# A change to a kernel

A Trainium2 kernel in raw Bass. Each change is traced through the code before it is run; then its result is given, and at the end why.

## The inputs

From the reference program:

~~~python
D_MODEL = 1024
BATCH = 1
SEQ = 1024
DEPTH = 1
DEC_BATCH = 1
DEC_SEQ = 32
PAST_LEN = 128
CHUNK = 64
PLE_DIM = 256
MIX_WIDTH = D_MODEL
CONV_CH = MIX_WIDTH // 2
POOL_CH = MIX_WIDTH - CONV_CH
CONV_K = 31
POOL_WINDOWS = (2, 4, 8, 16)
N_POOL_GROUPS = len(POOL_WINDOWS)
POOL_GROUP = POOL_CH // N_POOL_GROUPS
POOL_HIST = max(POOL_WINDOWS) - 1
IN_COLS = 2 * CONV_CH + POOL_CH
N_EXPERT_GROUPS = 4
EXPERTS_PER_GROUP = 8
N_EXPERTS = N_EXPERT_GROUPS * EXPERTS_PER_GROUP
TOP_K = 2
D_EXPERT = D_MODEL // 2
DISPATCH_BLOCK = 128
EPS = 1e-6
kernel_name = "hybrid_conv_pool_hmoe_stream_step"
~~~

The reference program's inputs, by name, type and shape:

~~~text
x_prompt: float32 [1, 1024, 1024]
x_sample: float32 [1, 32, 1024]
state_conv: float32 [1, 1, 30, 512]
state_pool: float32 [1, 1, 15, 512]
p_prompt: float32 [1, 1, 1024, 256]
p_sample: float32 [1, 1, 32, 256]
g_mix: float32 [1, 1024]
w_in: float32 [1, 1024, 1536]
w_dw: float32 [1, 31, 512]
b_dw: float32 [1, 512]
g_conv_ln: float32 [1, 512]
b_conv_ln: float32 [1, 512]
w_pw: float32 [1, 512, 512]
b_pw: float32 [1, 512]
w_pool: float32 [1, 4, 128, 128]
pool_scale: float32 [1, 512]
w_out: float32 [1, 1024, 1024]
g_ffn: float32 [1, 1024]
w_route_group: float32 [1, 1024, 4]
b_route_group: float32 [1, 4]
w_route_expert: float32 [1, 1024, 32]
b_route_expert: float32 [1, 32]
w_exp_gate: float32 [1, 32, 1024, 512]
w_exp_up: float32 [1, 32, 1024, 512]
w_exp_down: float32 [1, 32, 512, 1024]
g_ple: float32 [1, 1024]
w_ple_gate: float32 [1, 1024, 1024]
b_ple_gate: float32 [1, 1024]
w_ple_proj: float32 [1, 256, 1024]
g_final: float32 [1024]
~~~

## The kernel

This version passes the check below. Parts that the changes do not touch are left out, as marked.

~~~python
from contextlib import ExitStack
import concourse.bass as bass
from concourse import mybir
F32, F32R = mybir.dt.float32, mybir.dt.float32r
BF16, I32 = mybir.dt.bfloat16, mybir.dt.int32
ACT, ALU, AX = mybir.ActivationFunctionType, mybir.AluOpType, mybir.AxisListType
P = 128
D, SEQ, DEC, CH = 1024, 1024, 32, 512
PLE, TAPS, POOL_HIST, POOL_GROUPS = 256, 31, 15, 4
POOL_TAPS = 6
CONV_HIST = TAPS - 1
GROUPS, PER_GROUP, D_EXP = 4, 8, 512
# ... lines 13 to 37 left out
GATE, UP, DOWN = (0, 1), (2, 3), (4, 5)
def load_piece(eng, S, s, n, src):
    cols = D if s in DOWN else D_EXP
    eng.wait_ge(S.w_split[s], n + 1)
    eng.dma_start(S.w_raw[s].rearrange("p (k n) -> p k n", n=cols), src).then_inc(S.raw_loaded[s], 16)
def expert_piece(S, s, e):
    w = S.w_experts[s // 2]
    half = w.shape[2] // 2
    rows = slice((s % 2) * half, (s % 2 + 1) * half)
    return w[0, e, rows, :].rearrange("o (k p) n -> p (o k) n", p=P)
# ... lines 48 to 52 left out
def piece_lo(eng, S, n, s):
    eng.wait_ge(S.w_hi_ready[s], n + 1)
    eng.tensor_tensor(S.w_lo[s][:, :], S.w_raw[s], S.w_hi[s][:, :].bitcast(F32), ALU.subtract)\
       .then_inc(S.w_split[s], 1)
# ... lines 57 to 67 left out
def constants_and_norm(nc, S, x_prompt, x_sample, state_conv, state_pool, g_mix, w_dw, b_dw,
# ... lines 69 to 71 left out
    with ExitStack() as ctx:
# ... lines 73 to 86 left out
        of_batch = lambda b: slice(b * BATCH, (b + 1) * BATCH)
        tiles = lambda b: range(b * BATCH, (b + 1) * BATCH)
        with nc.Block() as block:
# ... lines 90 to 149 left out
            def _(dve):
# ... lines 151 to 158 left out
                def take_lo(b):
                    for t in tiles(b):
                        dve.wait_ge(hi_ready, t + 1)
                        cols = slice(t * P, (t + 1) * P)
# ... lines 163 to 192 left out
def in_projection_conv_pool(nc, S, w_pw, w_pool):
    A_PAD, U_PAD = CONV_HIST, POOL_HIST
    with ExitStack() as ctx:
# ... lines 196 to 215 left out
        with nc.Block() as block:
# ... lines 217 to 367 left out
            def _(pe):
                with pe.Fori(0, KC) as c:
                    for s, banks in ((0, a_bank), (1, g_bank), (2, u_bank)):
                        pe.wait_ge(w_split[s], c + 1)
                        for n in range(CHUNKS):
# ... lines 373 to 378 left out
                            cols = slice(n * CHUNK, (n + 1) * CHUNK)
# ... lines 380 to 387 left out
def mixer_outputs(nc, S, w_out):
    with ExitStack() as ctx:
# ... lines 390 to 401 left out
        cols = [slice(n * CHUNK, (n + 1) * CHUNK) for n in range(CHUNKS)]
# ... lines 403 to 521 left out
def out_projection(nc, S, x_prompt, x_sample, g_ffn, w_rg, w_re):
    HALF = KD // 2
    with ExitStack() as ctx:
# ... lines 525 to 538 left out
        with nc.Block() as block:
            @block.sync
            def _(sp):
# ... lines 542 to 555 left out
                for t in range(3):
                    tile(t)
                    for s in (2 * t, 2 * t + 1):
                        sp.sem_inc(S.w_split[s], 1)
                        load_piece(sp, S, s, 0, expert_piece(S, s, slice(0, 1)))
# ... lines 561 to 575 left out
            def _(act):
# ... lines 577 to 579 left out
                def take_hi(t, i):
                    ks = slice(i * HALF, (i + 1) * HALF)
# ... lines 582 to 606 left out
            def _(dve):
                def take_lo(t, i):
                    ks = slice(i * HALF, (i + 1) * HALF)
# ... lines 610 to 634 left out
                    take_lo(t + 1, 1)
                    norm(t)
                add(TILES - 1)
                norm(TILES - 1)
            @block.tensor
            def _(pe):
                def products(t):
                    pe.wait_ge(added, t + 1)
                    for i in range(2):
                        pe.wait_ge(lo_ready, t * 2 + (i + 1))
                        for k in range(i * HALF, (i + 1) * HALF):
                            for h in range(2):
                                half = slice(h * 512, (h + 1) * 512)
                                last = matmul3(pe, ps[h][:, :], o_hi[:, k, :], o_lo[:, k, :], S.wo_hi[:, k, half],
                                               S.wo_lo[:, k, half], k == 0, k == KD - 1)
                        last.then_inc(used, 1)
                def turn(t):
                    pe.wait_ge(h2_ready, t + 1)
                    for k in range(KD):
                        last = pe.transpose(ps_t[:, k, :], h2[:, k * P:(k + 1) * P], S.ident[:, :])
                    last.then_inc(turned, 1)
                def route(t):
                    pe.wait_ge(h2t_ready, t + 1)
                    for k in range(KD):
                        last = pe.matmul(S.ps_route[:, bass.ds(t, 1), :], h2_t[:, k, :], w_route[:, k, :],
                                         start=(k == 0), stop=(k == KD - 1))
                    last.then_inc(S.routed, 1)
                pe.sem_inc(turned, 1)
                products(0)
                products(1)
                turn(0)
                pe.wait_ge(route_loaded, 32)
                with pe.Fori(2, TILES) as t:
                    products(t)
                    route(t - 2)
                    turn(t - 1)
                route(TILES - 2)
                turn(TILES - 1)
                route(TILES - 1)
def routing(nc, S, b_rg, b_re):
    T, E, G, C8 = TILES, EXPERTS, GROUPS, PER_GROUP
    with ExitStack() as ctx:
        sb = lambda n, s, d=F32: ctx.enter_context(nc.sbuf_tensor(n, s, d))
        sem = lambda n: S.stack.enter_context(nc.semaphore(n))
        bias = sb("route_bias", [P, G + E])
        lg = sb("logits", [P, T, G + E])
        idx = sb("iota_experts", [P, E])
        valid = sb("valid_rows", [P, T])
        first_row = sb("first_rows", [P, 2, T])
        lane, tile_of = sb("iota_lanes", [P, P]), sb("tile_numbers", [P, 2, T])
        own_lane = sb("own_lane", [P, 1])
        at_row = sb("at_row", [P, 2 * T, P], BF16)
        at_item, token_parts = sb("at_item", [P, 2 * T, ITEMS], BF16), sb("token_parts", [P, 2 * T, 2, ITEMS], BF16)
        tri = sb("earlier", [P, P], BF16)
        ones_b = sb("ones_b", [P, P], BF16)
        best, gsel, gw = (sb(n, [P, T]) for n in ("best", "group", "group_weight"))
        g4, g4b = sb("group_work", [P, T, G]), sb("group_onehot", [P, T, G])
        e32, esel, e8, e8b = sb("e32", [P, T, G, C8]), sb("esel", [P, T, C8]), sb("e8", [P, T, C8]), sb("e8b", [P, T, C8])
        m1, m2 = sb("m1", [P, T]), sb("m2", [P, T])
        eid = sb("eid", [P, 2, T])
        oh = [sb(f"onehot{k}", [P, T, E]) for k in range(2)]
        ohs = sb("onehot_sum", [P, T, E], BF16)
        tot, base, rank = sb("tile_totals", [P, T, E]), sb("tile_base", [P, T + 1, E]), sb("rank", [P, T, E])
        t32 = sb("t32", [P, T, E])
        limit, further = sb("block_starts", [P, MAX_BLOCKS - 1]), sb("further_blocks", [P, E, MAX_BLOCKS - 1])
        tokens_low = sb("item_tokens_low", [P, ITEMS])
        over, cum, cum2 = sb("over", [P, E]), sb("cum", [P, E]), sb("cum2", [P, E])
        rk, osk, item, s18 = (sb(n, [P, 2, T]) for n in ("rk", "osk", "item", "s18"))
        blk, in_item = sb("rank_blocks", [P, 2, T]), sb("row_in_item", [P, 2, T])
        ended = sb("ended_experts", [P, ITEMS + 1, E])
        number, owner, n1 = sb("item_numbers", [P, ITEMS + 1]), sb("item_owners", [P, ITEMS + 1]), sb("n1", [P, 1])
        ps_rank = ctx.enter_context(nc.psum_tensor("ps_rank", [P, T, E], F32))
        ps_tot = ctx.enter_context(nc.psum_tensor("ps_tot", [P, T, E], F32))
        ps_items = ctx.enter_context(nc.psum_tensor("ps_items", [P, 2, ITEMS], F32))
        bias_loaded, made, exp_ready = sem("bias_loaded"), sem("tables_made"), sem("exp_ready")
        chain, to_exp, to_rank, ranked = sem("route_chain"), sem("to_exp"), sem("to_rank"), sem("ranked")
        to_place, placed = sem("to_place"), sem("placed")
        bc = lambda ap, shape: ap.to_broadcast(shape)
        with nc.Block() as block:
            @block.sync
            def _(sp):
                sp.dma_start(bias[:, 0:G], b_rg[0].partition_broadcast(P)).then_inc(bias_loaded, 16)
                sp.dma_start(bias[:, G:], b_re[0].partition_broadcast(P)).then_inc(bias_loaded, 16)
                for s in GATE + UP:
                    load_piece(sp, S, s, 1, expert_piece(S, s, slice(1, 2)))
                sp.wait_ge(S.y_cleared, 16 * (ITEMS - EXPERTS))
            @block.gpsimd
            def _(pool):
                pool.iota(idx[:, :], pattern=[[1, E]], base=0, channel_multiplier=0, allow_small_or_imprecise_dtypes=True)
                pool.iota(number[:, :], pattern=[[1, ITEMS + 1]], base=0, channel_multiplier=0,
                          allow_small_or_imprecise_dtypes=True)
                pool.iota(lane[:, :], pattern=[[1, P]], base=0, channel_multiplier=0, allow_small_or_imprecise_dtypes=True)
                pool.iota(limit[:, :], pattern=[[P, MAX_BLOCKS - 1]], base=P, channel_multiplier=0,
                          allow_small_or_imprecise_dtypes=True)
                pool.iota(own_lane[:, :], pattern=[[0, 1]], base=0, channel_multiplier=1,
                          allow_small_or_imprecise_dtypes=True)
                pool.iota(tile_of[:, :, :], pattern=[[0, 2], [1, T]], base=0, channel_multiplier=0,
                          allow_small_or_imprecise_dtypes=True)
                pool.memset(valid[:, :], 1.0)
                pool.memset(tri[:, :], 1.0)
                pool.memset(first_row[:, :, 0:T - 1], 0.0)
                pool.iota(first_row[:, :, T - 1], pattern=[[0, 2]], base=0, channel_multiplier=1,
                          allow_small_or_imprecise_dtypes=True)
                pool.memset(ones_b[:, :], 1.0).then_inc(made, 1)
                pool.wait_ge(made, 1)
                pool.affine_select(out=valid[:, T - 1:T], in_=valid[:, T - 1:T], compare_op=ALU.is_ge, fill=0.0,
                                   base=-GAP, pattern=[[0, 1]], channel_multiplier=1).then_inc(made, 1)
                pool.wait_ge(made, 2)
                pool.affine_select(out=valid[:, T - 1:T], in_=valid[:, T - 1:T], compare_op=ALU.is_ge, fill=0.0,
# ... lines 744 to 751 stand in the diff
            def _(act):
                for s in GATE + UP:
                    piece_hi(act, S, 0, s, None)
                act.wait_ge(to_exp, 1)
                act.activation(g4[:, :, :], g4[:, :, :], ACT.Exp).then_inc(exp_ready, 1)
                act.wait_ge(to_exp, 2)
                act.activation(m2[:, :], m2[:, :], ACT.Exp).then_inc(exp_ready, 1)
                for s in DOWN:
                    piece_hi(act, S, 0, s, None)
            @block.tensor
            def _(pe):
                pe.wait_ge(made, 3)
                pe.wait_ge(to_rank, 1)
                pe.matmul(ps_tot[:, :, :], ones_b[:, :], ohs[:, :, :], start=True, stop=True)
                pe.matmul(ps_rank[:, :, :], tri[:, :], ohs[:, :, :], start=True, stop=True).then_inc(ranked, 1)
                pe.wait_ge(to_place, 1)
                for a in range(2 * T):
                    last = pe.matmul(ps_items[:, :, :], at_row[:, a, :], token_parts[:, a, :, :],
                                     start=(a == 0), stop=(a == 2 * T - 1))
                last.then_inc(placed, 1)
            @block.vector
            def _(dve):
                links = [0]
                def step(ins):
                    links[0] += 1
                    ins.then_inc(chain, 1)
                    dve.wait_ge(chain, links[0])
                tt = lambda o, a, b, op: step(dve.tensor_tensor(o, a, b, op))
                ts = lambda o, a, s1, s2, o1, o2=None: step(
                    dve.tensor_scalar(o, a, s1, s2, o1) if o2 is None else dve.tensor_scalar(o, a, s1, s2, o1, o2))
                red = lambda o, a, op: step(dve.tensor_reduce(o, a, AX.X, op))
                def argfirst(out, values, best, n, work):
                    tt(work, values, bc(best.unsqueeze(2), [P, T, n]), ALU.is_equal)
                    step(dve.scalar_tensor_tensor(work, bc(idx[:, 0:n].unsqueeze(1), [P, T, n]), -float(E), work,
                                                  ALU.add, ALU.mult))
                    red(out, work, ALU.min)
                    ts(out, out, float(E), None, ALU.add)
                dve.wait_ge(made, 3)
                dve.wait_ge(bias_loaded, 32)
                dve.wait_ge(S.routed, T)
                tt(lg[:, :, :], S.ps_route[:, :, :], bc(bias[:, :].unsqueeze(1), [P, T, G + E]), ALU.add)
                red(best[:, :], lg[:, :, 0:G], ALU.max)
                argfirst(gsel[:, :], lg[:, :, 0:G], best[:, :], G, g4[:, :, :])
                tt(g4[:, :, :], lg[:, :, 0:G], bc(best[:, :].unsqueeze(2), [P, T, G]), ALU.subtract)
                dve.sem_inc(to_exp, 1)
                tt(g4b[:, :, :], bc(idx[:, 0:G].unsqueeze(1), [P, T, G]), bc(gsel[:, :].unsqueeze(2), [P, T, G]), ALU.is_equal)
                tt(e32[:, :, :, :], lg[:, :, G:].rearrange("p t (g e) -> p t g e", g=G),
                   bc(g4b[:, :, :].unsqueeze(3), [P, T, G, C8]), ALU.mult)
                tt(esel[:, :, :], e32[:, :, 0, :], e32[:, :, 1, :], ALU.add)
                tt(esel[:, :, :], esel[:, :, :], e32[:, :, 2, :], ALU.add)
                tt(esel[:, :, :], esel[:, :, :], e32[:, :, 3, :], ALU.add)
                red(m1[:, :], esel[:, :, :], ALU.max)
                argfirst(eid[:, 0, :], esel[:, :, :], m1[:, :], C8, e8[:, :, :])
                tt(e8[:, :, :], bc(idx[:, 0:C8].unsqueeze(1), [P, T, C8]), bc(eid[:, 0, :].unsqueeze(2), [P, T, C8]),
                   ALU.is_equal)
                step(dve.scalar_tensor_tensor(e8b[:, :, :], e8[:, :, :], -1e30, esel[:, :, :], ALU.mult, ALU.add))
                red(m2[:, :], e8b[:, :, :], ALU.max)
                argfirst(eid[:, 1, :], e8b[:, :, :], m2[:, :], C8, e8[:, :, :])
                tt(m2[:, :], m2[:, :], m1[:, :], ALU.subtract)
                dve.sem_inc(to_exp, 1)
                for k in range(2):
                    step(dve.scalar_tensor_tensor(eid[:, k, :], gsel[:, :], float(C8), eid[:, k, :], ALU.mult, ALU.add))
                    step(dve.scalar_tensor_tensor(eid[:, k, :], eid[:, k, :], 1.0, valid[:, :], ALU.add, ALU.mult))
                    ts(eid[:, k, :], eid[:, k, :], -1.0, None, ALU.add)
                    tt(oh[k][:, :, :], bc(idx[:, :].unsqueeze(1), [P, T, E]), bc(eid[:, k, :].unsqueeze(2), [P, T, E]),
                       ALU.is_equal)
                tt(ohs[:, :, :], oh[0][:, :, :], oh[1][:, :, :], ALU.add)
                dve.sem_inc(to_rank, 1)
                dve.wait_ge(ranked, 1)
                step(dve.tensor_copy(tot[:, :, :], ps_tot[:, :, :]))
                step(dve.memset(base[:, 0, :], 0.0))
                for t in range(T):
                    tt(base[:, t + 1, :], base[:, t, :], tot[:, t, :], ALU.add)
                tt(rank[:, :, :], ps_rank[:, :, :], base[:, 0:T, :], ALU.add)
                for k in range(2):
                    tt(t32[:, :, :], oh[k][:, :, :], rank[:, :, :], ALU.mult)
                    red(rk[:, k, :], t32[:, :, :], ALU.add)
                total = base[:, T, :]
                more = [P, E, MAX_BLOCKS - 1]
                tt(further[:, :, :], bc(total.unsqueeze(2), more), bc(limit[:, :].unsqueeze(1), more), ALU.is_gt)
                red(over[:, :], further[:, :, :], ALU.add)
                ts(over[:, :], over[:, :], 1.0, None, ALU.add)
                src, dst, d = over, cum, 1
                while d < E:
                    tt(dst[:, d:], src[:, d:], src[:, 0:E - d], ALU.add)
                    step(dve.tensor_copy(dst[:, 0:d], src[:, 0:d]))
                    src, dst, d = dst, (cum2 if dst is cum else cum), 2 * d
                incl = src
                tt(over[:, :], incl[:, :], over[:, :], ALU.subtract)
                for k in range(2):
                    tt(t32[:, :, :], oh[k][:, :, :], bc(over[:, :].unsqueeze(1), [P, T, E]), ALU.mult)
                    red(osk[:, k, :], t32[:, :, :], ALU.add)
                shape = [P, 2 * T, MAX_BLOCKS - 1]
                ranks = rk[:, :, :].rearrange("p k t -> p (k t)").unsqueeze(2)
                tt(further[:, 0:2 * T, :], bc(ranks, shape), bc(limit[:, :].unsqueeze(1), shape), ALU.is_ge)
                red(blk[:, :, :].rearrange("p k t -> p (k t)"), further[:, 0:2 * T, :], ALU.add)
                step(dve.scalar_tensor_tensor(in_item[:, :, :], blk[:, :, :], -float(P), rk[:, :, :], ALU.mult, ALU.add))
                tt(item[:, :, :], osk[:, :, :], blk[:, :, :], ALU.add)
                v2 = bc(valid[:, :].unsqueeze(1), [P, 2, T])
                step(dve.scalar_tensor_tensor(item[:, :, :], item[:, :, :], 1.0, v2, ALU.add, ALU.mult))
                ts(item[:, :, :], item[:, :, :], -1.0, None, ALU.add)
                flat = lambda ap: ap.rearrange("p k t -> p (k t)").unsqueeze(2)
                tt(at_row[:, :, :], bc(lane[:, :].unsqueeze(1), [P, 2 * T, P]), bc(flat(in_item[:, :, :]), [P, 2 * T, P]),
                   ALU.is_equal)
                tt(at_item[:, :, :], bc(number[:, 0:ITEMS].unsqueeze(1), [P, 2 * T, ITEMS]),
                   bc(flat(item[:, :, :]), [P, 2 * T, ITEMS]), ALU.is_equal)
                ts(token_parts[:, :, 0, :], at_item[:, :, :], own_lane[:, :], None, ALU.mult)
                tt(token_parts[:, :, 1, :], at_item[:, :, :], bc(flat(tile_of[:, :, :]), [P, 2 * T, ITEMS]), ALU.mult)
                dve.sem_inc(to_place, 1)
                ts(n1[:, :], incl[:, E - 1:E], -1.0, None, ALU.add)
                step(dve.tensor_copy(S.last_item[:, :], n1[:, :]))
                dve.wait_ge(placed, 1)
                step(dve.tensor_copy(tokens_low[:, :], ps_items[:, 0, :]))
                step(dve.scalar_tensor_tensor(tokens_low[:, :], ps_items[:, 1, :], float(P), tokens_low[:, :],
# ... lines 866 to 871 stand in the diff
                tt(item[:, :, :], first_row[:, :, :], item[:, :, :], ALU.subtract)
                tt(s18[:, :, :], s18[:, :, :], item[:, :, :], ALU.add)
                step(dve.tensor_copy(S.out_row[:, :, :], s18[:, :, :]))
                shape = [P, ITEMS + 1, E]
                tt(ended[:, :, :], bc(incl[:, :].unsqueeze(1), shape), bc(number[:, :].unsqueeze(2), shape), ALU.is_le)
                red(owner[:, :], ended[:, :, :], ALU.add)
                step(dve.tensor_copy(S.item_expert[:, :], owner[:, :]))
                dve.wait_ge(exp_ready, 2)
                red(gw[:, :], g4[:, :, :], ALU.add)
                step(dve.reciprocal(gw[:, :], gw[:, :]))
                ts(best[:, :], m2[:, :], 1.0, None, ALU.add)
                step(dve.reciprocal(best[:, :], best[:, :]))
                tt(S.gate[:, 0, :], best[:, :], gw[:, :], ALU.mult)
                tt(S.gate[:, 1, :], S.gate[:, 0, :], m2[:, :], ALU.mult)
def experts(nc, S, ple_gate, ple_proj, gains, p_prompt):
    with ExitStack() as ctx:
        sb = lambda n, s, d=F32: ctx.enter_context(nc.sbuf_tensor(n, s, d))
        sem = lambda n: S.stack.enter_context(nc.semaphore(n))
        w_hi, w_lo, w_split, w_used = S.w_hi, S.w_lo, S.w_split, S.w_used
        x = S.x_tokens
        x_hi, x_lo = sb("xt_hi", [P, KD, P], F32R), sb("xt_lo", [P, KD, P], F32R)
        act_g, hid = sb("act_gate", [P, D_EXP]), sb("hidden", [P, D_EXP])
        h_hi, h_lo = sb("ht_hi", [P, KE, P], F32R), sb("ht_lo", [P, KE, P], F32R)
        y = sb("y_tile", [P, D])
        psum = lambda n, s: ctx.enter_context(nc.psum_tensor(n, s, F32))
        ps_x, ps_g, ps_u, ps_h, ps_y = (psum("ps_x", [P, KD, P]), psum("ps_g", [P, D_EXP]), psum("ps_u", [P, D_EXP]),
                                        psum("ps_h", [P, KE, P]), psum("ps_y", [P, D]))
        x_gathered = S.x_gathered
        x_turned, xh_ready, xl_ready = (sem(n) for n in (
            "x_turned", "xh_ready", "xl_ready"))
        silu_ready, hid_ready, hid_turned, hh_ready, hl_ready = (sem(n) for n in (
            "silu_ready", "hid_ready", "hid_turned", "hh_ready", "hl_ready"))
        y_left, y_stored = sem("y_left"), sem("y_stored")
        final_of = lambda eng: eng.value_load(S.last_item[0:1, 0:1], min_val=EXPERTS - 1, max_val=ITEMS - 1)
        expert_of = lambda eng, i: eng.value_load(S.item_expert[0:1, bass.ds(i, 1)], min_val=0, max_val=EXPERTS - 1)
        kgu = PIECE // D_EXP
        kdn = PIECE // D
        with nc.Block() as block:
            @block.sync
            def _(sp):
                with sp.Fori(1, EXPERTS - 1) as e:
                    for s in GATE + UP:
                        load_piece(sp, S, s, e + 1, expert_piece(S, s, bass.ds(e + 1, 1)))
                    for s in DOWN:
                        load_piece(sp, S, s, e, expert_piece(S, s, bass.ds(e, 1)))
                for s in DOWN:
                    load_piece(sp, S, s, EXPERTS - 1, expert_piece(S, s, slice(EXPERTS - 1, EXPERTS)))
                for s in range(5):
                    w, k = (ple_gate, 2 * s) if s < 4 else (ple_proj, 0)
                    sp.wait_ge(w_split[s], EXPERTS + 1)
                    sp.dma_start(S.w_raw[s].rearrange("p (k n) -> p k n", n=D), w[:, k:k + 2, :]).then_inc(S.raw_loaded[s], 16)
                for rows, src in zip((S.g_ple_rows, S.b_ple_rows, S.g_final_rows), gains):
                    sp.dma_start(rows[:, :], src.partition_broadcast(P)).then_inc(S.ple_rows_loaded, 16)
                sp.dma_start(S.p_in[:, :], p_prompt[0, 0, 0:P, :]).then_inc(S.p_loaded, 16)
                sp.wait_ge(S.ple_rows_loaded, 48)
                sp.wait_ge(S.raw_loaded[4], (EXPERTS + 1) * 16)
            @block.gpsimd
            def _(pool):
                n_last = final_of(pool)
                def gather(i):
                    pool.wait_ge(S.x_gathered, i * 16)
                    pool.wait_ge(x_turned, i)
                    pool.sem_inc(S.waits_met, 1)
                    gather_tokens(pool, S, i)
                gather(1)
                with pool.Fori(1, n_last) as i:
                    gather(i + 1)
                    e, last = expert_of(pool, i), expert_of(pool, i - 1)
                    with pool.If(e != last):
                        piece_lo(pool, S, e, 3)
                with pool.If(expert_of(pool, n_last - 1) != EXPERTS - 1):
                    piece_lo(pool, S, EXPERTS - 1, 3)
                piece_lo(pool, S, EXPERTS, 3)
            @block.scalar
            def _(act):
                end = final_of(act)
                def take_hi(now, before, slots, items):
                    with act.If(now != before):
                        for s in slots:
                            piece_hi(act, S, now, s, items)
                def x_to_hi(i):
                    act.wait_ge(x_turned, i + 1)
                    act.activation(x_hi[:, :, :], ps_x[:, :, :], ACT.Copy).then_inc(xh_ready, 1)
                def leave_y(i):
                    act.wait_ge(w_used[5], i + 1)
                    act.wait_ge(y_stored, i * 16 + 16)
                    act.activation(y[:, :], ps_y[:, :], ACT.Copy).then_inc(y_left, 1)
                    act.wait_ge(y_left, i + 2)
                    act.dma_start(S.y_rows[bass.ds(i * P, P), :], y[:, :]).then_inc(y_stored, 16)
                def iteration(i, first=False, final=False):
                    if first:
                        take_hi(expert_of(act, 1), 0, GATE, 1)
                    act.wait_ge(w_used[1], i + 1)
                    act.activation(act_g[:, :], ps_g[:, :], ACT.Silu).then_inc(silu_ready, 1)
                    e = 0 if first else expert_of(act, i)
                    if final:
                        for s in GATE + UP:
                            piece_hi(act, S, EXPERTS, s, i + 1)
                    else:
                        take_hi(expert_of(act, i + 1), e, UP if first else GATE + UP, i + 1)
                        x_to_hi(i + 1)
                    if not first:
                        take_hi(e, expert_of(act, i - 1), DOWN, i)
                        leave_y(i - 1)
                    act.wait_ge(hid_turned, i + 1)
                    act.activation(h_hi[:, :, :], ps_h[:, :, :], ACT.Copy).then_inc(hh_ready, 1)
                act.sem_inc(y_left, 1)
                act.sem_inc(y_stored, 16)
                x_to_hi(0)
                iteration(0, first=True)
                with act.Fori(1, end) as i:
                    iteration(i)
                iteration(end, final=True)
                leave_y(end)
                act.wait_ge(y_stored, end * 16 + 32)
                act.sem_inc(S.waits_met, 1)
            @block.vector
            def _(dve):
                end = final_of(dve)
                def take_lo(now, before, slots):
                    with dve.If(now != before):
                        for s in slots:
                            piece_lo(dve, S, now, s)
                def x_to_lo(i):
                    dve.wait_ge(xh_ready, i + 1)
                    dve.tensor_tensor(x_lo[:, :, :], ps_x[:, :, :], x_hi[:, :, :].bitcast(F32), ALU.subtract)\
                       .then_inc(xl_ready, 1)
                def iteration(i, first=False, final=False):
                    e = 0 if first else expert_of(dve, i)
                    if final:
                        for s in (0, 1, 2):
                            piece_lo(dve, S, EXPERTS, s)
                    else:
                        take_lo(expert_of(dve, i + 1), e, (0, 1, 2))
                    dve.wait_ge(silu_ready, i + 1)
                    dve.wait_ge(w_used[3], i + 1)
                    dve.tensor_tensor(hid[:, :], ps_u[:, :], act_g[:, :], ALU.mult).then_inc(hid_ready, 1)
                    if not final:
                        x_to_lo(i + 1)
                    if not first:
                        take_lo(e, expert_of(dve, i - 1), DOWN)
                    dve.wait_ge(hh_ready, i + 1)
# ... lines 1014 to 1019 stand in the diff
                iteration(end, final=True)
            @block.tensor
            def _(pe):
                end = final_of(pe)
                def turn_x(i):
                    pe.wait_ge(x_gathered, i * 16 + 16)
                    for k in range(KD):
                        last = pe.transpose(ps_x[:, k, :], x[:, k * P:(k + 1) * P], S.ident[:, :])
                    last.then_inc(x_turned, 1)
                def gate_up(i, e):
                    pe.wait_ge(xl_ready, i + 1)
                    for slots, ps in ((GATE, ps_g), (UP, ps_u)):
                        for s in slots:
                            pe.wait_ge(w_split[s], e + 2)
                            for j in range(kgu):
                                k = (s % 2) * kgu + j
                                cols = slice(j * D_EXP, (j + 1) * D_EXP)
                                last = matmul3(pe, ps[:, :], x_hi[:, k, :], x_lo[:, k, :], w_hi[s][:, cols],
                                               w_lo[s][:, cols], k == 0, k == KD - 1)
                            last.then_inc(w_used[s], 1)
                def down(i, e):
                    pe.wait_ge(hl_ready, i + 1)
                    pe.wait_ge(y_left, i + 1)
                    for s in DOWN:
                        pe.wait_ge(w_split[s], e + 2)
                        for j in range(kdn):
                            k = (s % 2) * kdn + j
                            for h in range(2):
                                cols = slice(j * D + h * 512, j * D + (h + 1) * 512)
                                last = matmul3(pe, ps_y[:, h * 512:(h + 1) * 512], h_hi[:, k, :], h_lo[:, k, :],
                                               w_hi[s][:, cols], w_lo[s][:, cols], k == 0, k == KE - 1)
                        last.then_inc(w_used[s], 1)
                def turn_hid(i):
                    pe.wait_ge(hid_ready, i + 1)
                    for k in range(KE):
                        last = pe.transpose(ps_h[:, k, :], hid[:, k * P:(k + 1) * P], S.ident[:, :])
                    last.then_inc(hid_turned, 1)
                turn_x(0)
                gate_up(0, 0)
                turn_x(1)
                turn_hid(0)
                with pe.Fori(1, end) as i:
                    gate_up(i, expert_of(pe, i))
                    turn_x(i + 1)
                    down(i - 1, expert_of(pe, i - 1))
                    turn_hid(i)
                gate_up(end, EXPERTS - 1)
                down(end - 1, expert_of(pe, end - 1))
                turn_hid(end)
                down(end, EXPERTS - 1)
def embedding_gate(nc, S, p_prompt, p_sample, y_prompt, y_sample):
    KP = PLE // P
    with ExitStack() as ctx:
        sb = lambda n, s, d=F32: ctx.enter_context(nc.sbuf_tensor(n, s, d))
        sem = lambda n: S.stack.enter_context(nc.semaphore(n))
        x3_pair = S.w_raw[0].rearrange("p (j n) -> p j n", n=D)
        room = [S.w_raw[s][:, h * D:(h + 1) * D] for s in (1, 2, 3, 5) for h in range(2)]
        x3 = lambda t: x3_pair[:, t % 2, :] if type(t) is int else x3_pair[:, bass.ds(t % 2, 1), :]
        x2, y1, y2, h3, sgm, x4, out, junk1 = room
        junk2 = sb("junk62", [P, D])
        g_rows, b_rows, f_rows, p_in, p_loaded = S.g_ple_rows, S.b_ple_rows, S.g_final_rows, S.p_in, S.p_loaded
        h_hi, h_lo = sb("h3t_hi", [P, KD, P], F32R), sb("h3t_lo", [P, KD, P], F32R)
        p_hi, p_lo = sb("pt_hi", [P, KP, P], F32R), sb("pt_lo", [P, KP, P], F32R)
        rows = sb("gather_rows", [P, 2], I32)
        gate = sb("gate_cols", [P, 2])
        ss, ms, rstd = sb("ss6", [P, 2]), sb("ms6", [P, 2]), sb("rstd6", [P, 2])
        psum = lambda n, s: ctx.enter_context(nc.psum_tensor(n, s, F32))
        ps_g, ps_p, ps_h, ps_pt = psum("ps_gate", [P, D]), psum("ps_proj", [P, D]), psum("ps_h3t", [P, KD, P]), psum("ps_pt", [P, KP, P])
        proj_hi_ready, proj_ready = sem("proj_hi_ready"), sem("proj_ready")
        x2_loaded, y1_in, y2_in, picked = (sem(n) for n in ("x2_in_loaded", "y1_gathered", "y2_gathered", "picked"))
        x3_part, x3_ready, h3_ready, turned, p_turned = (sem(n) for n in (
            "x3_part", "x3_ready", "h3_ready", "h3_turned", "p_turned"))
        hi_ready, lo_ready, p_hi_ready, p_lo_ready = (sem(n) for n in ("h3_hi", "h3_lo", "p_hi_ready", "p_lo_ready"))
        squared, mean_ready, rstd_ready = ([sem(f"{n}{i}") for i in range(2)] for n in ("sq6_", "ms6_", "rstd6_"))
        gates, biased, sig_ready, projected, scaled = (sem(n) for n in ("gates_ready", "biased", "sig6_ready", "projected", "scaled6"))
        x4_ready, out_ready, out_stored = sem("x4_ready"), sem("out_ready"), sem("out_stored")
        def weights(halves, k, half):
            return halves[k // 2][:, (k % 2) * D + half.start:(k % 2) * D + half.stop]
        with nc.Block() as block:
            @block.sync
            def _(sp):
# ... lines 1101 to 1108 left out
                whole, sample = slice(0, P), slice(GAP, GAP + DEC)
# ... lines 1110 to 1251 left out
            def _(pe):
# ... lines 1253 to 1262 left out
                def gate_products(t):
                    pe.wait_ge(lo_ready, t + 1)
                    for k in range(KD):
                        for h in range(2):
                            half = slice(h * 512, (h + 1) * 512)
# ... lines 1268 to 1270 left out
                def proj_products(t):
                    pe.wait_ge(p_lo_ready, t + 1)
                    for k in range(KP):
                        for h in range(2):
                            half = slice(h * 512, (h + 1) * 512)
# ... lines 1276 to 1293 left out
    S = Shared()
    S.x2_rows = nc.dram_tensor("x2_rows", [ROWS, D], F32).ap()
    S.h2_rows = nc.dram_tensor("h2_rows", [ROWS, D], F32).ap()
    S.y_rows = nc.dram_tensor("y_rows", [ITEMS * P, D], F32).ap()
    S.conv_p, S.pool_p, S.conv_s, S.pool_s = o["conv_p"], o["pool_p"], o["conv_s"], o["pool_s"]
    with ExitStack() as whole:
        S.stack = whole
        sb = lambda n, s, d=F32, at=whole: at.enter_context(nc.sbuf_tensor(n, s, d))
        S.ident, S.ones, S.minus_half = sb("ident", [P, P]), sb("ones", [P, P]), sb("minus_half", [P, 4])
        S.zero = sb("zero_rows", [P, P])
        S.gate, S.out_row = sb("gates", [P, 2, TILES]), sb("out_rows", [P, 2, TILES], I32)
        S.last_item, S.item_expert = sb("last_item", [P, 1], I32), sb("item_expert", [P, ITEMS + 1], I32)
        S.item_tokens = sb("item_tokens", [P, ITEMS], I32)
        S.mix_w_loaded = whole.enter_context(nc.semaphore("mix_w_loaded"))
        S.waits_met = whole.enter_context(nc.semaphore("waits_met"))
        S.routed = whole.enter_context(nc.semaphore("routed"))
        S.raw_loaded, S.w_hi_ready, S.w_split, S.w_used = (
            [whole.enter_context(nc.semaphore(f"{n}{s}")) for s in range(6)] for n in
            ("raw_loaded", "w_hi_ready", "w_split", "w_used"))
        S.w_experts = (i["w_exp_gate"], i["w_exp_up"], i["w_exp_down"])
        S.par = sb("par", [P, KC, P_ALL])
# ... lines 1315 to 1320 left out
        S.conv, S.pooled = part(COLS, KC), part(COLS, KC)
        S.w_pw, S.w_pool = part(CH, KC), part(P, KC)
        S.state_rows = region[0:90, at[0]:at[0] + CH]
        assert at[0] + CH <= 6 * PIECE
        S.state_stored, S.y_cleared = (whole.enter_context(nc.semaphore(n)) for n in ("state_stored", "y_cleared"))
        S.w_raw = [region[:, s * PIECE:(s + 1) * PIECE] for s in range(6)]
        S.room = [S.w_raw[s][:, h * D:(h + 1) * D] for s in range(6) for h in range(2)]
        S.w_in = i["w_in"][0].rearrange("(k p) n -> p k n", p=P)
        S.w_in_loaded, S.w_in_hi_ready, S.w_in_split = (
            [whole.enter_context(nc.semaphore(f"{n}{s}")) for s in range(PARTS)] for n in
            ("w_in_loaded", "w_in_hi_ready", "w_in_split"))
# ... lines 1332 to 1353 left out
        S.g_ple_rows, S.b_ple_rows, S.g_final_rows = (sb(n, [P, D]) for n in ("g_ple_rows", "b_ple_rows", "g_final_rows"))
        S.p_in = sb("p_in", [P, PLE])
        S.ple_rows_loaded, S.p_loaded = (whole.enter_context(nc.semaphore(n)) for n in ("ple_rows_loaded", "p_loaded"))
# ... lines 1357 to 1374 left out
~~~

## The check

Each version is built for the chip and then run in the instruction-level simulator with its race detector on. The run must end, and the outputs must be finite and agree with the reference within bounds. A version can fail by a data race, a semaphore race, a deadlock, NaN or inf, wrong values, a read of memory that it has not written, or a refusal by the build. The simulator fills memory that was never written with NaN and refuses most reads of bytes that still belong to an earlier tile.

## Change 1, to the kernel above

~~~diff
--- before.py
+++ after.py
@@ -744,8 +744,6 @@
                                    base=GAP + DEC - 1, pattern=[[0, 1]], channel_multiplier=-1)
                 pool.affine_select(out=tri[:, :], in_=tri[:, :], compare_op=ALU.is_gt, fill=0.0,
                                    base=0, pattern=[[1, P]], channel_multiplier=-1).then_inc(made, 1)
-                for s in range(6):
-                    piece_lo(pool, S, 0, s)
                 pool.wait_ge(S.tokens_ready, 1)
                 gather_tokens(pool, S, 0)
             @block.scalar
@@ -866,6 +864,8 @@
                                               ALU.mult, ALU.add))
                 step(dve.tensor_copy(S.item_tokens[:, :], tokens_low[:, :]))
                 dve.sem_inc(S.tokens_ready, 1)
+                for s in GATE:
+                    piece_lo(dve, S, 0, s)
                 step(dve.scalar_tensor_tensor(s18[:, :, :], osk[:, :, :], float(P), rk[:, :, :], ALU.mult, ALU.add))
                 tt(s18[:, :, :], s18[:, :, :], v2, ALU.mult)
                 tt(item[:, :, :], first_row[:, :, :], v2, ALU.mult)
@@ -1014,6 +1014,8 @@
                     dve.tensor_tensor(h_lo[:, :, :], ps_h[:, :, :], h_hi[:, :, :].bitcast(F32), ALU.subtract)\
                        .then_inc(hl_ready, 1)
                 x_to_lo(0)
+                for s in UP + DOWN:
+                    piece_lo(dve, S, 0, s)
                 iteration(0, first=True)
                 with dve.Fori(1, end) as i:
                     iteration(i)
~~~

### Trace

1. The diff, in order.
 - Hunk 1: the pool queue in `routing` loses `piece_lo(pool, S, 0, s)` for slots 0 to 5. Each call waited on `w_hi_ready[s]` >= 1, read `w_raw[s]` and `w_hi[s]`, wrote `w_lo[s]` and incremented `w_split[s]`.
 - Hunk 2: the vector queue in `routing` gains `piece_lo` for GATE (slots 0, 1) after `dve.sem_inc(S.tokens_ready, 1)`.
 - Hunk 3: the vector queue in `experts` gains `piece_lo` for UP + DOWN (slots 2 to 5) after `x_to_lo(0)`, before `iteration(0, first=True)`.

2. Operands. `piece_lo` is one `tensor_tensor` from SBUF to SBUF, and the vector queue already issues it in `take_lo`. The names `GATE`, `UP`, `DOWN` and `piece_lo` are global. Nothing is allocated, so space is unchanged. This closes legality.

3. Counts on `w_split[s]`. `out_projection` runs `sp.sem_inc(S.w_split[s], 1)`, giving 1, and `load_piece(..., 0, ...)` waits for n + 1 = 1. Piece 0's lo half brings it to 2. The PE agrees: `pe.wait_ge(w_split[s], e + 2)` is 2 for expert 0, and the last ordinary expert, e = 31, needs 33 = `EXPERTS + 1`. So exactly one increment precedes piece 0, and piece 0's lo half is what makes 2.

4. Hunk 1, waits that leave. The pool no longer waits on `w_hi_ready[0..5]`. It proceeds to `pool.wait_ge(S.tokens_ready, 1)` and gathers the tokens; that gather needs no weight slot in the printed lines. No ordering it needs is lost there.

5. Hunk 2, GATE. The scalar queue starts `routing` with `piece_hi(act, S, 0, s, None)` for slots 0 to 3, before `act.wait_ge(to_exp, 1)`. Can the vector queue wait there for something behind it? `w_hi_ready[0]` and `w_hi_ready[1]` come from `piece_hi`, fed by loads issued in `out_projection`. Neither needs a later vector instruction. `w_split[0]` and `w_split[1]` reach 2. The neighbours in the `step` chain use `chain` alone, so the two calls do not disturb `links`. GATE closes.

6. Who needs `w_split` = 2 while `routing` runs? The sync queue there has `for s in GATE + UP: load_piece(sp, S, s, 1, ...)`, and `load_piece` starts with `eng.wait_ge(S.w_split[s], n + 1)`, so >= 2. Trips:
 - s = 0: satisfied by hunk 2, DMA issued.
 - s = 1: likewise.
 - s = 2: `w_split[2]` is 1. The increment to 2 was on the pool in `routing`; now its only source is hunk 3, in the vector function of `experts`.
 - s = 3: the same, never reached.

7. Question: can the vector queue enter `experts` while sync is still in `routing`? That depends on whether a `Block` joins the engines at its end. The code leans on such a join. In `experts`, `final_of(pool)`, `final_of(act)` and `final_of(pe)` load `S.last_item` with no wait. It is written by `dve.tensor_copy(S.last_item[:, :], n1[:, :])`, whose only increment is `chain`, which no other queue waits on. The same holds for `S.item_expert`, written after `tokens_ready`. Also, `x_hi` can take memory released by `routing`'s `ExitStack`, with no semaphore printed to protect it. A race-free passing version therefore needs these accesses ordered after vector's work in `routing`, which a join at the block's end would give.

8. With that join, sync stops at s = 2 in `routing` waiting for `w_split[2]` >= 2. Vector finishes `routing`, reaches the block's end and waits for sync. `piece_lo(dve, S, 0, 2)` lies behind that point. Neither moves: a cycle on every schedule. No other printed line increments `w_split[2]` in that interval; the scalar queue's `piece_hi` is followed in `w_hi_ready`, not `w_split`.

9. Hunk 3, remaining check. DOWN alone would be harmless: piece 1 of slots 4 and 5 is loaded only in `experts` (`load_piece(sp, S, s, e, ...)` with e = 1 waits for 2), after vector can run. `w_hi_ready[4]` and `[5]` come from the scalar queue in `routing`. Vector's `x_to_lo(0)` needs `xh_ready` from `x_to_hi(0)`, at the head of scalar's work. The order of slots 2 to 5 before `iteration(0)` meets PE's `gate_up(0, 0)` waiting for 2 without a cycle. So only UP breaks.

10. Weighing. Operands, GATE and DOWN hold. The UP loads issued by sync in `routing` wait for increments that now lie beyond the block's end. This is met before `experts` starts and does not depend on timing, so a hang is the forecast. What remains uncertain is only the join at the block's end, which the unguarded loads of `S.last_item` strongly support.

Verdict before the run: it deadlocks (chance of passing: 4 in 100).

### Result

The version deadlocked.

~~~text
DeadlockException: Deadlock detected!
simulate(): machine quiescent with 5 timeline(s) still parked — deadlock:
  Core 0: PL waits for ACT, ACT waits for PL.
  The program has branches, so an instruction said to be still to come may never run.
  Core 0: PL is stuck at I-2333 (EventSemaphore, just before kernel.py:905): barrier_Pool_Activation_PE_DVE_SP_gather (Sem96) is 3 and must be >= 4. ACT I-3318 (Drain, just before kernel.py:1174) would add 1, but comes 112 instructions after I-2325, where ACT is stuck; 8 more instructions would add to it.
  Core 0: ACT is stuck at I-2325 (EventSemaphore, just before kernel.py:905): barrier_Pool_Activation_PE_DVE_SP_release (Sem97) is 0 and must be >= 1. PL I-2334 (EventSemaphore, just before kernel.py:905) would add 4, but comes 1 instruction after I-2333, where PL is stuck; 2 more instructions would add to it.
  Core 0: SP is stuck at I-2034 (DMACopy, kernel.py:42): w_split2 (Sem117) is 1 and must be >= 2. DVE I-2786 (TensorTensor, kernel.py:55) would add 1, but comes 6 instructions after I-2329, where DVE is stuck; 3 more instructions would add to it.
  Core 0: DVE is stuck at I-2329 (EventSemaphore, just before kernel.py:905): barrier_Pool_Activation_PE_DVE_SP_release (Sem97) is 0 and must be >= 1. PL I-2334 (EventSemaphore, just before kernel.py:905) would add 4, but comes 1 instruction after I-2333, where PL is stuck; 2 more instructions would add to it.
  ... the rest is left out
~~~

## Trying a fix

Step 8 found this fault. SP at I-2034 sees `w_split2` at 1, needing 2; the DVE `TensorTensor` I-2786 sits behind the block-end barrier (I-2329). Slot 3 has the same slip. UP's lo halves must run in `routing`; DOWN's first reload is in `experts`, so DOWN may stay.

~~~diff
--- before.py
+++ after.py
@@ -865,5 +865,5 @@
                 step(dve.tensor_copy(S.item_tokens[:, :], tokens_low[:, :]))
                 dve.sem_inc(S.tokens_ready, 1)
-                for s in GATE:
+                for s in GATE + UP:
                     piece_lo(dve, S, 0, s)
                 step(dve.scalar_tensor_tensor(s18[:, :, :], osk[:, :, :], float(P), rk[:, :, :], ALU.mult, ALU.add))
@@ -1015,5 +1015,5 @@
                        .then_inc(hl_ready, 1)
                 x_to_lo(0)
-                for s in UP + DOWN:
+                for s in DOWN:
                     piece_lo(dve, S, 0, s)
                 iteration(0, first=True)
~~~

The vector queue now raises `w_split` to 2 for slots 0 to 3 inside `routing`, after scalar's `piece_hi` for them, which precedes its `to_exp` waits. Sync can then issue all four loads. Each slot still gets one increment for piece 0, and space is unchanged. The remaining risk is DOWN in `experts`: its waits look satisfied, but the left-out body of `piece_hi` could hide a conflict. A pass is likely. Chance of passing: 93 in 100.

The patched version passed the check.

The run confirms that slots 0 to 3 in `routing` with DOWN in `experts` pass the check; it was not run on a chip. The patch cures the fault and keeps every lo half of piece 0 off the pool; it gives up UP's place in `experts`. The pool still takes slot 3 of the later pieces there. "UP's lo halves must run in `routing`" is too strong: moving sync's two UP `load_piece` calls into `experts` would be another place to mend. Neither hunk was tested alone.

## Why change 1 failed

A block ends only when every engine arrives, so no wait inside it may depend on an increment in a later block. The message's barrier lines show that join. Before the change, the pool's `piece_lo` calls in `routing` served the UP loads of the same block.

A chip would hang too (not run): these are ordinary semaphore waits, and the Trainium skill's page on debugging hangs names unsatisfiable waits as a cause.

The trace in hindsight. Steps 6, 7 and 8 decided the case and hold. The join was inferred from the unguarded loads of `S.last_item`, and the result settles that doubt. Steps 4 and 5 rested partly on unprinted bodies of `gather_tokens` and `piece_hi`. The patched version keeps the GATE and DOWN placements that steps 5 and 9 cleared, and moves only UP's.

To carry over. When an increment moves from one `nc.Block` to a later one, check every wait on that semaphore in the earlier block, on all queues including the loads on sync, since a queue held there keeps the barrier shut before the moved increment.
